# A change to a kernel

A Trainium2 kernel in raw Bass. Each change is traced through the code before it is run; then its result is given, and at the end why.

## The inputs

From the reference program:

~~~python
D_MODEL = 1024
BATCH = 1
SEQ = 512
DEPTH = 2
CHUNK = 64
LN_EPS = 1e-5
GMLP_HEADS = 4
GMLP_WIDTH = D_MODEL
GMLP_HEAD_DIM = GMLP_WIDTH // GMLP_HEADS
GMLP_BLOCK = 128
POOL_WINDOWS = (2, 4, 8, 16)
POOL_GROUPS = len(POOL_WINDOWS)
POOL_WIDTH = D_MODEL
POOL_GROUP_DIM = POOL_WIDTH // POOL_GROUPS
EVEN_IN = 3 * GMLP_WIDTH + 2 * POOL_WIDTH
EVEN_MIX = GMLP_WIDTH + POOL_WIDTH
MLA_HEADS = 16
MLA_NOPE = 128
MLA_ROPE = 64
MLA_V = 128
MLA_Q_RANK = 256
MLA_KV_RANK = 128
MLA_WIDTH = MLA_HEADS * MLA_V
ODD_IN = MLA_Q_RANK + MLA_KV_RANK + MLA_ROPE + MLA_WIDTH
ROPE_THETA = 10000.0
Q_BLOCK = 128
ATTN_SCALE = (MLA_NOPE + MLA_ROPE) ** -0.5
DEEPNORM_ALPHA = (2.0 * DEPTH) ** 0.25
DEEPNORM_BETA = (8.0 * DEPTH) ** -0.25
N_EVEN = (DEPTH + 1) // 2
N_ODD = DEPTH // 2
D_MIX = D_MODEL
D_RET = D_MIX // 2
D_SB = D_MIX - D_RET
RET_HEADS = 4
RET_HEAD_DIM = D_RET // RET_HEADS
SB_HEADS = 8
SB_HEAD_DIM = D_SB // SB_HEADS
ROPE_BASE = 10000.0
EPS = 1e-6
ADA_SCALE = 0.2
def setup_inputs(seed=0):
    out = dict(first_inputs(seed))
    for name, value in second_inputs(seed + 1).items():
        if name != "x":
            out[name + "_2"] = value
    return out
def setup_inputs(seed=0):
    import zlib
    import numpy as np
    out = dict(_drawn_inputs(seed))
    spreads = {}
    factors = {'ada_b': 8.0,
     'gmlp_norm_g': 8.0,
     'gmlp_norm_b': 8.0,
     'gmlp_bs': 8.0,
     'pool_b': 8.0,
     'pool_scale': 4.383,
     'mla_q_norm_g': 8.0,
     'mla_kv_norm_g': 8.0,
     'norm_g_2': 8.0,
     'b_ada_2': 3.576,
     'final_g_2': 2.809}
    for name, (base, spread) in spreads.items():
        noise = np.random.default_rng([zlib.crc32(name.encode()), seed]).standard_normal(out[name].shape)
        drawn = base * np.exp(spread * noise) if base else spread * noise
        out[name] = __import__('jax').numpy.asarray(drawn.astype(out[name].dtype))
    for name, factor in factors.items():
        out[name] = (out[name] * factor).astype(out[name].dtype)
    return out
~~~

## The kernel

This version passes the check below. Parts that the changes do not touch are left out, as marked.

~~~python
import itertools
from contextlib import ExitStack
import numpy as np
import concourse.bass as bass
from concourse import mybir
F32 = mybir.dt.float32
F32R = mybir.dt.float32r
I32 = mybir.dt.int32
ALU = mybir.AluOpType
ACT = mybir.ActivationFunctionType
AX = mybir.AxisListType
P = 128
D = 1024
S = 512
# ... lines 15 to 33 left out
HALF_BLOCKS = 4
ITEMS = 2 * HALF_BLOCKS + DC - HALF_BLOCKS
# ... lines 36 to 65 left out
def plan_steps():
# ... lines 67 to 112 left out
    def border(l, last):
        ln, both = l < 3, l == 2
# ... lines 115 to 122 left out
        def blocks(part):
            steps.append(dict(op="blocks" if l < 4 else "final", l=l, part=part))
# ... lines 125 to 127 left out
        s, rho = column_sums(0)
# ... lines 129 to 131 left out
        if both:
            steps.append(dict(op="stat_bcast", **rho))
            out_half(1, at[2], at[3])
        left = dict(s=s["stat"], rho=both and rho["stat"])
# ... lines 136 to 138 left out
        blocks(0)
        steps[-1].update(left)
        steps.append(dict(op="out_add", l=l - 1, last=last[-1:], half=1))
        blocks(1)
# ... lines 143 to 145 left out
        s, rho = column_sums(1)
        right = dict(s=s["stat"], rho=both and rho["stat"])
# ... lines 148 to 150 left out
        if both:
            steps.append(dict(op="fours", l=l, items=range(3, 4)))
            steps.append(dict(op="stat_bcast", **rho))
        if l < 4:
            steps.append(dict(op="fours", l=l, items=range({1: 3, 2: 4, 3: 2}[l], ITEMS)))
        blocks(2)
        steps[-1].update(right, left_rho=left["rho"])
# ... lines 158 to 190 left out
    steps.append(dict(op="mixb_split", part=range(6)))
    steps.append(dict(op="out_early"))
    pool_mm(3)
    steps.append(dict(op="mixb_split", part=(6, 7), T=T))
# ... lines 195 to 243 left out
    for l in (2, 3):
        base = 8 * (l - 2)
        norm = None
        for u in range(8):
# ... lines 248 to 280 left out
            if u == 7:
                steps.append(dict(op="mix_split", l=l, high=range(2), low=range(4)))
            chunk("VT", None, l=l, u=u, g=base + u, tmp=u >= SP_PAIRS, cast=u >= SP_PAIRS)
            after_tile(T)
            if u == 7:
                steps.append(dict(op="mix_split", l=l, high=range(2, 6), low=range(4, 6)))
# ... lines 287 to 289 left out
        def out_part(*part):
            steps.append(dict(op="out_part", l=l, T=T, C=C, part=part))
# ... lines 292 to 297 left out
        steps.append(dict(op="mix_split", l=l, high=(6,), low=(6,)))
# ... lines 299 to 305 left out
        steps.append(dict(op="mix_split", l=l, high=(7,), low=(7,)))
# ... lines 307 to 316 left out
def build(nc, wt, adat, colst, matst, rmatst, xt, pos, wst, bst, poolt, decayt, rot, out):
# ... lines 318 to 327 left out
    with ExitStack() as ctx:
        def sem(name):
            return ctx.enter_context(nc.semaphore(name))
# ... lines 331 to 390 left out
        sum1 = place("sum1", [P, S], F32)
# ... lines 392 to 476 left out
        bank = ctx.enter_context(nc.psum_tensor("bank", [P, 8, S], F32))
# ... lines 478 to 506 left out
        lower_done = sem("lower_done")
        seen_done = sem("seen_done")
        chunk_full = sem("chunk_full")
        chunk_taken = sem("chunk_taken")
        post_done = sem("post_done")
        val_done = sem("val_done")
        cast_done = sem("cast_done")
        cols_done = sem("cols_done")
        first_full = sem("first_full")
        first_cols = sem("first_cols")
        ada_half = sem("ada_half")
        h_t = sem("h_t")
        h_hi_done = sem("h_hi_done")
        h_v_done = sem("h_v_done")
        h_lo_done = sem("h_lo_done")
        left_full = sem("left_full")
        left_done = sem("left_done")
        x_new = sem("x_new")
        sums_done = sem("sums_done")
        last_sq = sem("last_sq")
        sq_part_done = sem("sq_part_done")
        gains_done = sem("gains_done")
        gain_part_done = sem("gain_part_done")
# ... lines 530 to 535 stand in the diff
        str_done = sem("str_done")
        stb_done = sem("stb_done")
        stb_scale = sem("stb_scale")
        v_var_done = sem("v_var_done")
        v_sd_done = sem("v_sd_done")
        rows_full = sem("rows_full")
        rb_done = sem("rb_done")
        ws_done = sem("ws_done")
        sv_full = sem("sv_full")
        sv_taken = sem("sv_taken")
        pad_done = sem("pad_done")
        mixb_hi_done = sem("mixb_hi_done")
        mixb_lo_done = sem("mixb_lo_done")
        ang_done = sem("ang_done")
        trig_done = sem("trig_done")
        sq_done = sem("sq_done")
        qk_val = sem("qk_val")
        qk_hi = sem("qk_hi")
        qk_lo = sem("qk_lo")
        fin_done = sem("fin_done")
        out_done = sem("out_done")
        sc_full = sem("sc_full")
        max_done = sem("max_done")
# ... lines 559 to 666 left out
        def cols_full(si):
            return sum(d["lhs"] != "derived" for d in stats[:si + 1])
        def split_with(T):
            if T in spare_tiles:
                return []
            if T + 1 in spare_tiles:
                return [T + 2]
            tiles = [T + 1] if T + 1 < NT else []
            return tiles + [T + 2] if T + 2 in spare_tiles else tiles
        LEFT, RIGHT, ALL = slice(0, S // 2), slice(S // 2, S), slice(0, S)
        HALVES = (LEFT, RIGHT)
        def columns(d):
            return slice(0, NB) if d["half"] is None else slice(2 * d["half"], 2 * d["half"] + 2)
        BLOCK = [(k, tok) for tok in HALVES for k in range(HALF_BLOCKS)] + [(k, ALL) for k in range(HALF_BLOCKS, DC)]
        MIX_ORDER = [4, 5, 6, 7, 0, 1, 2, 3]
        av_parts = av_both[:].rearrange("p b e (x r) -> p b (e x) r", r=64)
        av_high, av_low = av_parts[:, :, 0:4:3, :], av_parts[:, :, 1:3, :]
        H_T_BASE = {1: 0, 2: ITEMS, 3: 2 * ITEMS}
        RET_UNIT = [8 * (r // RH) + SP_PAIRS + r % RH for r in range(2 * RH)]
        HEAD_CHUNK = tile_done[head_tile - 1][1]
        stats = [d for d in steps if d["op"] == "stat_cols"]
        RET_INDEX = {d["stat"]: i for i, d in enumerate(d for d in stats if d["lhs"] == "ret2")}
# ... lines 689 to 694 stand in the diff
        kinds = [d for d in steps if d["op"] == "chunk"]
        Y_CHUNK = {d["g"]: d["C"] for d in kinds if d["kind"] == "Y" and d["e"] == 1}
        AG_CHUNK = {d["g"]: d["C"] for d in kinds if d["kind"] == "AG"}
        PAIRED = {d["C"] for d in kinds if (d["kind"], d.get("h"), d.get("c")) == ("V", 0, 0)}
        FOURS = {d["C"]: kinds[i:i + 4] for i, d in enumerate(kinds) if (d["kind"], d.get("n", d.get("u"))) in
                 (("QC", 0), ("AQ", 0))}
        IN_FOURS = {C + i for C in FOURS for i in range(4)}
        BORDER_FOUR = dict(zip((1, 2, 3), FOURS.values()))
        OUT0_FIRST = next(d for d in kinds if d["kind"] == "OUT0")
        OUT1_FIRST = next(d for d in kinds if d["kind"] == "OUT1")
        OUT1_EARLY = 6
        FIRST_TURN = {d["l"]: d for d in kinds if d["kind"] == "VT" and d["u"] == 0}
        OUT3_SECOND = next(d for d in kinds if d["kind"] == "OUT3" and d["n"] == 2)
        OUT3_EARLY = 4
        ENTRY_REDUX = next(d["C"] for d in kinds if d["kind"] == "redux" and d["units"] == GROUPS[3])
        QC_CHUNK = min(d["C"] for d in kinds if d["kind"] == "QC")
        XB_LAST = max(d["C"] for d in kinds if d["kind"] == "XB")
        SPLIT_POST = {d["C"]: d["post"] for d in kinds if d["kind"] in ("AQ", "AK", "VT") and d["u"] < SP_PAIRS}
        LAST_IN_HALVES = [d for d in kinds if d.get("halves")]
        HALF_COUNT = {d["C"]: i + 1 for i, d in enumerate(LAST_IN_HALVES)}
        CHUNK_BANK, RIGHT_BANK, BEFORE_IN_BANK, last_in = {}, {}, {}, {}
        for d in kinds:
# ... lines 717 to 745 left out
        before = None
# ... lines 747 to 756 left out
        def _(sp):
# ... lines 758 to 813 left out
            for half, tok in enumerate(HALVES):
                for n in range(DC):
                    sp.wait_ge(fin_done, DC * half + n + 1)
                    sp.dma_start(out[:, n, tok], outf[:, n, tok]).then_inc(out_done, 16)
            sp.wait_ge(out_done, 32 * DC)
        @block.tensor
        def _(pe):
# ... lines 821 to 848 left out
            def fours(l, items):
# ... lines 850 to 856 left out
                def product(d, k, tok, start, stop):
                    T, a = d["T"], k * HD + d["sub"] * P
                    return mm3(bank[:, CHUNK_BANK[d["C"]], tok], w_hi[wb[T]][:, a:a + P], w_lo[wb[T]][:, a:a + P],
                               h_hi[:, k, tok], h_lo[:, k, tok], start, stop)
                rounds = [j for j in items if BLOCK[j][0] < FOUR_ROUNDS]
                for j in rounds:
                    k, tok = BLOCK[j]
                    pe.wait_ge(h_lo_done, H_BASE[l] + j + 1)
                    for d in order:
# ... lines 866 to 872 left out
                        product(d, k, tok, j == 0, False)
                if ITEMS - 1 in items:
                    for d in four:
                        for k in range(FOUR_ROUNDS, DC):
                            pe.wait_ge(h_lo_done, H_BASE[l] + ITEMS - DC + k + 1)
# ... lines 878 to 880 left out
            def out_half(d):
                tok = HALVES[d["half"]]
                for c, k in d["pairs"]:
# ... lines 884 to 896 left out
                    dst = bank[:, (RIGHT_BANK if d["half"] else CHUNK_BANK)[C], tok]
                    ins = mm3(dst, w_hi[wb[T]][:, a:a + P], w_lo[wb[T]][:, a:a + P], rh[:, f_in, tok],
                              rl[:, f_in, tok], first, final)
# ... lines 900 to 908 left out
            def last_sums(l, half):
                blocks = (2 * half, 2 * half + 1)
# ... lines 911 to 917 left out
                for i, part in enumerate((sum2, sum1)):
                    for b in blocks:
                        pe.matmul(bank[:, 7, NB * i + b:NB * i + b + 1], part[:, b * P:(b + 1) * P], ones[:, 0:1],
# ... lines 921 to 927 left out
                for b in blocks:
# ... lines 929 to 931 left out
                for b in blocks:
# ... lines 933 to 954 left out
            def out_part(d):
                T, C = d["T"], d["C"]
                for i in d["part"]:
# ... lines 958 to 1166 left out
            for d in steps:
# ... lines 1168 to 1200 left out
                elif op == "out_part":
                    if d["l"] == 3 and d["part"] == (DC - 1,):
# ... lines 1203 to 1205 left out
                elif op == "stat_cols":
                    lhs, si = d["lhs"], d["stat"]
                    column = ones[:, 0:1]
                    blocks = [slice(b * P, (b + 1) * P) for b in range(NB)]
# ... lines 1210 to 1213 left out
                    elif lhs == "squares":
# ... lines 1215 to 1217 left out
                        for b in (2 * d["half"], 2 * d["half"] + 1):
                            pe.matmul(bank[:, 7, b:b + 1], sum2[:, blocks[b]], column, start=b == 0, stop=False,
                                      skip_group_check=True)
                        pe.wait_ge(last_sq, squares_counted(d["border"] - 1, d["half"]) - 1)
                        for b in (2 * d["half"], 2 * d["half"] + 1):
                            pe.matmul(bank[:, 7, b:b + 1], sum1[:, blocks[b]], column, start=False, stop=False,
                                      skip_group_check=True)
                        pe.wait_ge(last_sq, squares_counted(d["border"] - 1, d["half"]))
                        for b in (2 * d["half"], 2 * d["half"] + 1):
                            ins = pe.matmul(bank[:, 7, b:b + 1], sqr[:, blocks[b]], column, start=False, stop=True,
                                            skip_group_check=True)
                    else:
                        if lhs in ("q2", "kv2"):
                            pe.wait_ge(sq_done, 1 if lhs == "q2" else 2)
                        else:
                            r = RET_INDEX[si]
# ... lines 1234 to 1237 left out
                        for b in range(NB):
                            ins = pe.matmul(bank[:, 7, b:b + 1], src[:, blocks[b]], column, start=True, stop=True)
                    ins.then_inc(stc_done, 1)
                elif op == "stat_bcast":
                    pe.wait_ge(str_done, d["stat"] + 1)
                    columns = range(NB) if d["half"] is None else (2 * d["half"], 2 * d["half"] + 1)
                    if d["half"] == 1:
                        if d["border"] == 4:
                            pe.wait_ge(fin_done, DC)
                        elif d["border"] == 2 and d["lhs"] == "sums":
                            pe.wait_ge(ln_t, HALF_BLOCKS)
# ... lines 1249 to 1256 left out
                    ins.then_inc(stb_done, 1)
# ... lines 1258 to 1353 left out
        def _(act):
            link = chain(act, "act")
            def split_tile(T):
                n = early_columns(T)
                act.wait_ge(w_landed[wb[T]], landed[T])
                j = T - head_tile
                if 2 <= j < MH // 2:
                    act.wait_ge(ql_full, 2 * (j - 1))
                elif j == MH // 2:
                    act.wait_ge(v_full, 2 * (j - 1))
                else:
                    wait_tile_done(act, before_in[T])
                act.activation(w_hi[wb[T]][:, 0:n], w_raw[wb[T]][:, 0:n], ACT.Copy).then_inc(w_hi_done, 1)
            def split_late(T, c):
                act.wait_ge(v_full, 2 * (T - head_tile - 1))
                act.activation(w_hi[wb[T]][:, c], w_raw[wb[T]][:, c], ACT.Copy).then_inc(uv_hi_done, 1)
            def high(l, j):
                k, tok = BLOCK[j]
                t = x[:, k, tok] if l == 1 else tmp[:, j % 2, tok]
                act.wait_ge(h_t, H_T_BASE[l] + j + 1)
                act.activation(h_hi[:, k, tok], t, ACT.Identity, scale=h_scale[:, l, k:k + 1],
                               bias=h_shift[:, l, k:k + 1]).then_inc(h_hi_done, 1)
            def stream(k):
                j = k + HALF_BLOCKS
                act.wait_ge(h_v_done, H_BASE[1] + j + 1)
                act.wait_ge(h_hi_done, H_BASE[1] + j + 1)
                act.activation(x[:, k, :], x[:, k, :], ACT.Identity, scale=col("ln_g", k),
# ... lines 1381 to 1390 stand in the diff
                    if part == 0:
                        affine(0)
                        affine(1)
                        high(2, 0)
                        affine(2)
                    elif part == 1:
                        high(2, 1)
                        affine(3)
# ... lines 1399 to 1406 stand in the diff
                    return
                for j in (range(0, 3), range(3, HALF_BLOCKS), range(HALF_BLOCKS, ITEMS))[part]:
                    high(l, j)
                    if l == 1 and j >= 2 * HALF_BLOCKS:
                        k = 2 * (j - 2 * HALF_BLOCKS)
                        stream(k)
                        stream(k + 1)
            def split_heads(d):
                kind, src = d["kind"], bank[:, CHUNK_BANK[d["C"]], :]
                if kind == "VT":
                    wait_unit_out(act, d["g"] - 1)
                    ins = act.activation(av_high, src.rearrange("p (b e r) -> p b e r", b=NB, e=2), ACT.Copy)
                else:
                    wait_unit_scores(act, d["g"] - 1)
                    for e in range(2):
                        own, other = slice(64 * e, 64 * e + 64), slice(64 - 64 * e, P - 64 * e)
                        if kind == "AK":
                            ins = act.activation(k_both[own, e, :], src[own, :], ACT.Copy)
                        else:
                            act.activation(q_dup[own, e, :], src[own, :], ACT.Copy, scale=0.125)
                            ins = act.activation(q_dup[other, e, :], src[own, :], ACT.Copy, scale=0.125)
                ins.then_inc(chunk_taken, 1)
            def chunk(d):
# ... lines 1430 to 1447 left out
                func, scale, bias = ACT.Copy, 1.0, 0.0
# ... lines 1449 to 1484 left out
            act.activation(rmats[:, 0:3, :].rearrange("p a b -> p (a b)"), rmats_raw[:, 0:3 * P],
                           ACT.Copy).then_inc(masks_done, 1)
            v_count = 0
            for d in steps:
# ... lines 1489 to 1497 left out
                        act.activation(v_sd[:], v_mv[:, :, 1], ACT.Sqrt, bias=col("eps", 0)).then_inc(v_sd_done, 1)
                elif op == "stat_cols":
                    c = columns(d)
                    act.wait_ge(stv_done, d["stat"] + 1)
                    act.activation(st_sd[:, c], st_var[:, c], ACT.Sqrt,
                                   bias=eps_ln[:] if d["mean"] else eps_rho[:] if d["lhs"] == "derived" else
                                   col("eps", d["eps"])).then_inc(sts_done, 1)
                elif op == "h" and d["l"] == 0:
                    for k in range(DC):
                        act.wait_ge(first_cols, k // 4 + 1)
                        act.wait_ge(x_landed[k // 2], 16)
                        act.activation(h_hi[:, k, :], x[:, k, :], ACT.Identity, scale=h_scale[:, 0, k:k + 1],
                                       bias=h_shift[:, 0, k:k + 1]).then_inc(h_hi_done, 1)
                elif op == "out_add":
                    l, half = d["l"], d["half"]
                    tok = HALVES[half]
                    act.wait_ge(sums_done, l + 1)
                    for c in d["last"]:
                        if half == 0:
                            act.wait_ge(left_done, HALF_COUNT[c["C"]])
                        else:
                            act.wait_ge(post_done, c["post"])
# ... lines 1520 to 1526 stand in the diff
                        act.activation(mixb_hi[:, n, :], park[:, n, :], ACT.Copy).then_inc(mixb_hi_done, 1)
                elif op == "trig":
                    act.wait_ge(ang_done, 1)
                    act.activation(sin1[:], ang[:, 1, :], ACT.Sin, scale=col("inv", 1)).then_inc(trig_done, 1)
                    act.wait_ge(ang_done, 2)
                    act.activation(cos1[:], ang[:, 2, :], ACT.Sin).then_inc(trig_done, 1)
                elif op == "head_entry":
                    act.wait_ge(qr_full, 1)
                    act.activation(qr_f[:], bank[:, 5, :], ACT.Copy).then_inc(qr_taken, 1)
                    act.wait_ge(qn_full, 1)
                    act.activation(qn_hi[:], bank[:, 7, :], ACT.Copy).then_inc(qn_hi_done, 1)
                    act.wait_ge(qr_val, 1)
                    for e in range(2):
                        r = slice(64 * e, 64 * e + 64)
                        act.activation(q_rot[0][e][r, :], rope_y[r, :], ACT.Copy).then_inc(qr_hi_done, 1)
                    act.wait_ge(ql_full, 1)
                    act.activation(ql_hi[:], bank[:, 7, :], ACT.Copy).then_inc(ql_hi_done, 1)
                    split_tile(splits_in(-1))
                elif op == "head":
                    t = d["h"]
                    here, ahead, before = 0 <= t < MH, t + 1 < MH, 0 <= t - 1 < MH
                    def exp(i):
# ... lines 1549 to 1557 left out
                    def copy_turned(i):
# ... lines 1559 to 1563 left out
                        act.activation(pT[:, 0:i + 1, i * P:(i + 1) * P],
                                       bank[:, bk, c0:c0 + (i + 1) * P].rearrange("p (a b) -> p a b", b=P),
                                       ACT.Copy).then_inc(t_taken, 1)
                    def copy_values(half):
# ... lines 1568 to 1571 left out
                        act.activation(v_tok[half][:].rearrange("p b d -> p (b d)"), bank[:, 5, :],
                                       ACT.Copy).then_inc(v_taken, 1)
                    def high_query():
                        act.wait_ge(qn_full, t + 2)
                        act.wait_ge(ql_full, t + 1)
                        act.activation(qn_hi[:], bank[:, 7, :], ACT.Copy).then_inc(qn_hi_done, 1)
                    T = splits_in(t)
                    def cast_rope(j):
# ... lines 1580 to 1582 left out
                        for e in range(2):
                            r = slice(64 * e, 64 * e + 64)
                            act.activation(q_rot[j % 2][e][r, :], rope_y[r, :], ACT.Copy).then_inc(qr_hi_done, 1)
# ... lines 1586 to 1597 left out
                    if rope_pair_at(t) is not None:
# ... lines 1599 to 1601 left out
                        act.activation(qr_f[:], bank[:, 5, :], ACT.Copy).then_inc(qr_taken, 1)
# ... lines 1603 to 1614 left out
                    if ahead and here:
                        act.wait_ge(ql_full, t + 2)
                        act.wait_ge(sc_full, NB * (t + 1))
                        act.activation(ql_hi[:], bank[:, 7, :], ACT.Copy).then_inc(ql_hi_done, 1)
# ... lines 1619 to 1630 left out
                elif op == "att_scores":
                    r = RH * (d["l"] - 2) + d["u"] - SP_PAIRS
                    for i in range(3):
                        n = (S, S, 2 * P)[i]
                        act.wait_ge(rs_val, 3 * r + i + 1)
                        act.activation(sp_hi[:, i, 0:n], sp_f[:, i, 0:n], ACT.Copy).then_inc(rs_hi_done, 1)
                elif op == "mix_split":
                    l = d["l"]
                    act.wait_ge(chunk_full, AG_CHUNK[8 * (l - 2) + 7] + 1)
                    for i in d["high"]:
                        k = MIX_ORDER[i]
                        act.wait_ge(mixf_done, 8 * (l - 2) + i + 1)
                        act.activation(h_hi[:, k, :], mixf[:, k, :], ACT.Copy).then_inc(m_hi_done, 1)
                elif op == "att_out" and d["u"] < SP_PAIRS:
                    act.wait_ge(ao_full, SP_PAIRS * (d["l"] - 2) + d["u"] + 1)
                    act.activation(o_other[0:64, :], bank[64:P, 2, :], ACT.Copy).then_inc(ao_other, 1)
                    act.activation(o_other[64:P, :], bank[0:64, 3, :], ACT.Copy).then_inc(ao_other, 1)
                elif op == "att_mid":
                    u, l = d["u"], d["l"]
                    if u < SP_PAIRS:
                        s = SP_PAIRS * (l - 2) + u
                        for i in range(5):
                            act.wait_ge(turned_full, 5 * s + i + 1)
                            act.activation(sp_hi[:, i, :], bank[:, 2 + i, :], ACT.Copy).then_inc(a_hi_done, 1)
# ... lines 1655 to 1661 left out
        def _(dve):
            link = chain(dve, "dve")
            def split_tile(T):
                n = early_columns(T)
                dve.wait_ge(w_hi_done, T + 1)
                dve.tensor_tensor(w_lo[wb[T]][:, 0:n], w_raw[wb[T]][:, 0:n], f(w_hi[wb[T]][:, 0:n]),
                                  ALU.subtract).then_inc(w_lo_done, 1)
            def split_late(T, c):
                dve.wait_ge(uv_hi_done, T - head_tile - 1)
                dve.tensor_tensor(w_lo[wb[T]][:, c], w_raw[wb[T]][:, c], f(w_hi[wb[T]][:, c]),
                                  ALU.subtract).then_inc(uv_lo_done, 1)
# ... lines 1673 to 1729 left out
            def chunk(d):
# ... lines 1731 to 1750 left out
                elif kind == "V":
# ... lines 1752 to 1763 left out
                    for i in range(2):
                        ins = dve.tensor_scalar(vn[:, h % 2, 2 * c + i, :], t[:, i * HD:(i + 1) * HD],
                                                v_mv[:, i, 0:1], v_rs[:, i:i + 1], ALU.subtract, ALU.mult)
# ... lines 1767 to 1769 left out
                elif kind == "Z":
# ... lines 1771 to 1773 left out
                    ins = dve.tensor_tensor(mixa_lo[:, n, :], park[:, n, :], f(mixa_hi[:, n, :]), ALU.subtract)
                elif kind == "XB":
# ... lines 1776 to 1790 left out
                    ins = dve.scalar_tensor_tensor(pooled[:, g % 2, n % 2, :], cur[:, PAD:], 1.0 / win,
                                                   src[:, PAD:], ALU.mult, ALU.subtract)
# ... lines 1793 to 1804 left out
                elif kind in ("OUT2", "OUT3"):
                    if n == 0:
                        dve.wait_ge(x_new, DC + ITEMS)
# ... lines 1808 to 1810 left out
                elif kind == "VT" and d["u"] < SP_PAIRS:
                    ins = dve.tensor_tensor(av_low, bank[:, CHUNK_BANK[C], :].rearrange("p (b e r) -> p b e r", b=NB, e=2),
                                            f(av_high), ALU.subtract)
                elif kind in ("AQ", "AK") and d["u"] < SP_PAIRS:
                    for e in range(2):
                        own, other = slice(64 * e, 64 * e + 64), slice(64 - 64 * e, P - 64 * e)
                        if kind == "AK":
                            ins = dve.tensor_tensor(k_both[other, e, :], bank[own, CHUNK_BANK[C], :], f(k_both[own, e, :]),
                                                    ALU.subtract)
                        else:
                            ins = dve.scalar_tensor_tensor(q_low[own, e, :], bank[own, CHUNK_BANK[C], :], 0.125,
                                                           f(q_dup[own, e, :]), ALU.mult, ALU.subtract)
                elif kind in ("AQ", "AK"):
# ... lines 1824 to 1828 left out
                    ins = dve.tensor_tensor(lo, rot_y[:], f(hi), ALU.subtract)
                elif kind == "VT":
                    dve.wait_ge(cast_done, d["cast"] + 1)
                    ins = dve.tensor_tensor(av_lo[:].rearrange("p b r -> p (b r)"), t,
                                            f(av_hi[:].rearrange("p b r -> p (b r)")), ALU.subtract)
                ins.then_inc(post_done, 1)
            def out_add(d):
                l, half = d["l"], d["half"]
                tok = HALVES[half]
                for c in d["last"]:
                    C, n = c["C"], c["n"]
                    if half == 0:
                        dve.wait_ge(left_full, HALF_COUNT[C])
                    else:
                        dve.wait_ge(chunk_full, C + 1)
                    dve.wait_ge(post_done, (c if half else d["last"][0])["post"] - 1)
                    g = 8 * (3 * l + 2) + n
                    weight = gate[:, l, n:n + 1] if l < 2 else mod[:, g:g + 1]
                    dst = (RIGHT_BANK if half else CHUNK_BANK)[C]
                    dve.scalar_tensor_tensor(x[:, n, tok], bank[:, dst, tok], weight, x[:, n, tok], ALU.mult,
                                             ALU.add).then_inc(post_done if half else left_done, 1)
            def low(l, j):
                k, tok = BLOCK[j]
                dve.wait_ge(h_hi_done, H_BASE[l] + j + 1)
                dve.wait_ge(h_v_done, H_BASE[l] + j + 1)
                dve.tensor_tensor(h_lo[:, k, tok], tmp[:, 2 + j % 2, tok], f(h_hi[:, k, tok]),
                                  ALU.subtract).then_inc(h_lo_done, 1)
            def plain(l, j, si):
                k, tok = BLOCK[j]
                if j in (0, HALF_BLOCKS):
                    dve.wait_ge(stb_scale, 2 * l - 1 + (j > 0))
                link(dve.tensor_tensor(x[:, k, tok], x[:, k, tok], bank[:, 6, tok], ALU.mult))
                if j in (0, HALF_BLOCKS):
# ... lines 1862 to 1867 stand in the diff
                    dve.wait_ge(stb_done, si + 1)
                if l == 2:
                    dve.wait_ge(x_new, DC + j + 1)
                dve.tensor_tensor(tmp[:, j % 2, tok], x[:, k, tok], bank[:, 4 if l == 2 else 6, tok],
                                  ALU.mult).then_inc(h_t, 1)
            def blocks(d):
                l, part, si, rho = d["l"], d["part"], d["s"], d["rho"]
                if l == 2 and part == 0:
                    plain(2, 0, si)
                    derived_root(rho)
                    plain(2, 1, si)
                    scaled(2, 0, rho)
                    plain(2, 2, si)
                    low(2, 0)
                elif l == 2 and part == 1:
                    scaled(2, 1, rho)
                    plain(2, 3, si)
                    low(2, 1)
                    scaled(2, 2, rho)
                elif l == 2:
                    low(2, 2)
                    scaled(2, 3, d["left_rho"])
# ... lines 1890 to 1900 stand in the diff
                    dve.memset(f(q_low[64:P, 0, :]), 0.0)
                    dve.memset(f(q_low[0:64, 1, :]), 0.0)
                else:
                    turn = plain if l == 1 else scaled
                    if part == 0:
                        turn(l, 0, si)
                        turn(l, 1, si)
                        low(l, 0)
                        turn(l, 2, si)
                    elif part == 1:
                        low(l, 1)
                        turn(l, 3, si)
                        low(l, 2)
                    else:
                        low(l, 3)
                        turn(l, 4, si)
                        for j in range(5, ITEMS):
                            turn(l, j, si)
                            low(l, j - 1)
                        low(l, ITEMS - 1)
            def final(d):
                half = d["part"] // 2
                tok = HALVES[half]
                dve.wait_ge(stb_done, d["s"] + 1)
                for n in (range(5), range(5, DC), range(DC))[d["part"]]:
                    dve.scalar_tensor_tensor(outf[:, n, tok], x[:, n, tok], col("final_g", n), bank[:, 6, tok],
                                             ALU.mult, ALU.mult).then_inc(fin_done, 1)
            def h_low(k):
                dve.wait_ge(h_hi_done, k + 1)
                dve.wait_ge(h_v_done, k + 1)
                dve.tensor_tensor(h_lo[:, k, :], tmp[:, 2 + k % 2, :], f(h_hi[:, k, :]),
                                  ALU.subtract).then_inc(h_lo_done, 1)
# ... lines 1933 to 1951 left out
            def statistics(d):
                si, w, c = d["stat"], 1.0 / d["width"], columns(d)
                def held(i):
                    return bank[:, 7, NB * i + c.start:NB * i + c.stop]
                dve.wait_ge(stc_done, cols_full(si))
# ... lines 1957 to 1964 left out
                if d["mean"]:
# ... lines 1966 to 1968 left out
                    dve.tensor_tensor(var, var, sq, ALU.subtract).then_inc(stv_done, 1)
                    if d["border"] == 2:
                        dve.scalar_tensor_tensor(p, mean, gain_sum[:, 1:2], held(3), ALU.mult, ALU.add)
                        link(dve.scalar_tensor_tensor(u, mean, gain_sum[:, 0:1], held(2), ALU.mult, ALU.subtract))
# ... lines 1973 to 1976 left out
                dve.wait_ge(sts_done, si + 1)
# ... lines 1978 to 1982 left out
            def derived_root(si):
                c = columns(stats[si])
                dve.wait_ge(sts_done, si + 1)
                dve.reciprocal(st_rho[:, c], st_sd[:, c]).then_inc(str_done, 1)
            def angles():
# ... lines 1988 to 1992 left out
                for dst, turn, more in ((a1, 0.0, 0.0), (a2, 0.25, HALF_PI)):
                    link(dve.tensor_scalar(rope_t[:], a0, INV_2PI, turn, ALU.mult, ALU.add))
                    link(dve.tensor_scalar(rope_t[:], rope_t[:], ROUND, None, ALU.add))
                    link(dve.tensor_scalar(rope_t[:], rope_t[:], ROUND, None, ALU.subtract))
# ... lines 1997 to 2015 left out
            def rope_low(j, e):
# ... lines 2017 to 2019 left out
                dve.tensor_tensor(rot[other, :], rope_y[r, :], f(rot[r, :]), ALU.subtract).then_inc(qr_lo_done, 1)
            def head(t):
# ... lines 2022 to 2024 left out
                def low_query():
                    dve.wait_ge(qn_hi_done, t + 2)
                    dve.tensor_tensor(qn_lo[:], bank[:, 7, :], f(qn_hi[:]), ALU.subtract).then_inc(qn_lo_done, 1)
# ... lines 2028 to 2051 left out
                if ahead and here:
                    dve.wait_ge(ql_hi_done, t + 2)
                    dve.tensor_tensor(ql_lo[:], bank[:, 7, :], f(ql_hi[:]), ALU.subtract).then_inc(ql_lo_done, 1)
# ... lines 2055 to 2081 left out
            for d in steps:
# ... lines 2083 to 2119 left out
                elif op == "mixb_split":
                    for n in d["part"]:
                        dve.wait_ge(mixb_hi_done, n + 1)
                        dve.tensor_tensor(mixb_lo[:, n, :], park[:, n, :], f(mixb_hi[:, n, :]),
                                          ALU.subtract).then_inc(mixb_lo_done, 1)
# ... lines 2125 to 2139 left out
                elif op == "blocks":
                    blocks(d)
# ... lines 2142 to 2170 left out
                elif op == "q_norm":
                    dve.wait_ge(stb_done, d["s"] + 1)
# ... lines 2173 to 2175 left out
                    for c in range(2):
                        dve.wait_ge(qk_hi, c + 1)
                        dve.tensor_tensor(qc_lo[:, c, :], qkv[:, c, :], f(qc_hi[:, c, :]),
                                          ALU.subtract).then_inc(qk_lo, 1)
                elif op == "kv_norm":
                    dve.wait_ge(stb_done, d["s"] + 1)
# ... lines 2182 to 2185 left out
                    dve.tensor_tensor(kv_lo[:], kv_f[:], f(kv_hi[:]), ALU.subtract).then_inc(qk_lo, 1)
                elif op == "k_rope":
                    rope(qkv[:, 3, :], cos1[:], sin1[:], rope_t[:], rope_y[:], 32, qk_val)
                    dve.wait_ge(qk_hi, 4)
                    dve.tensor_tensor(kr_lo[:], rope_y[:], f(kr_hi[:]), ALU.subtract).then_inc(qk_lo, 1)
                elif op == "head_entry":
# ... lines 2192 to 2194 left out
                    dve.tensor_tensor(qn_lo[:], bank[:, 7, :], f(qn_hi[:]), ALU.subtract).then_inc(qn_lo_done, 1)
# ... lines 2196 to 2198 left out
                    dve.tensor_tensor(ql_lo[:], bank[:, 7, :], f(ql_hi[:]), ALU.subtract).then_inc(ql_lo_done, 1)
# ... lines 2200 to 2228 left out
                elif op == "att_scores":
# ... lines 2230 to 2241 left out
                    for i in range(3):
                        n = (S, S, 2 * P)[i]
                        dve.wait_ge(rs_hi_done, 3 * r + i + 1)
                        dve.tensor_tensor(sp_lo[:, i, 0:n], sp_f[:, i, 0:n], f(sp_hi[:, i, 0:n]),
                                          ALU.subtract).then_inc(rs_lo_done, 1)
                elif op == "att_mid" and d["u"] < SP_PAIRS:
                    s = SP_PAIRS * (d["l"] - 2) + d["u"]
                    dve.wait_ge(turned_full, 5 * (s + 1))
                    for i in range(5):
                        dve.wait_ge(a_hi_done, 5 * s + i + 1)
                        dve.tensor_tensor(sp_lo[:, i, :], bank[:, 2 + i, :], f(sp_hi[:, i, :]),
                                          ALU.subtract).then_inc(a_lo_done, 1)
# ... lines 2254 to 2263 left out
                elif op == "ret_norm":
                    k = d["u"] - SP_PAIRS
                    g = 8 * (d["l"] - 2) + d["u"]
                    dve.wait_ge(stb_done, d["s"] + 1)
# ... lines 2268 to 2271 left out
                elif op == "mix_split":
                    l = d["l"]
                    for i in d["low"]:
                        k = MIX_ORDER[i]
                        dve.wait_ge(m_hi_done, DC * (l - 2) + i + 1)
                        dve.tensor_tensor(h_lo[:, k, :], mixf[:, k, :], f(h_hi[:, k, :]),
                                          ALU.subtract).then_inc(m_lo_done, 1)
                elif op == "late_low":
                    for t in split_with(d["T"]):
                        split_tile(t)
                    if d["ada"]:
                        ada_pieces(d["T"])
                elif op == "final":
                    final(d)
        @block.gpsimd
        def _(pool):
            link = chain(pool, "pool")
            def cast(dst, src):
                return pool.tensor_scalar(dst, src, 1.0, None, ALU.mult)
            def sums(n, mean):
                if mean:
                    if n == 0:
                        link(pool.tensor_scalar(sum1[:], x[:, 0, :], 1.0, None, ALU.mult))
                    else:
                        link(pool.tensor_tensor(sum1[:], sum1[:], x[:, n, :], ALU.add))
                if n == 0:
                    link(pool.tensor_tensor(sum2[:], x[:, 0, :], x[:, 0, :], ALU.mult))
                else:
                    link(pool.tensor_tensor(sqr[:], x[:, n, :], x[:, n, :], ALU.mult))
                    ins = pool.tensor_tensor(sum2[:], sum2[:], sqr[:], ALU.add)
                    if n == (DC - 2 if mean else DC - 3):
# ... lines 2303 to 2308 stand in the diff
            pool.tensor_scalar(strict, f(upper), -1.0, 1.0, ALU.mult, ALU.add).then_inc(lower_done, 1)
            for d in steps:
                op = d["op"]
                if op in ("att_scores", "att_scores2") and d["u"] < SP_PAIRS:
                    s = SP_PAIRS * (d["l"] - 2) + d["u"]
                    if s == 0 and op == "att_scores":
                        pool.wait_ge(lower_done, 1)
                    for t in range(3) if op == "att_scores" else range(3, 5):
                        at = sorted(c0 // P + i for _, i, c0 in Z_TILES[t])
                        blocks = beta[:, t, :].rearrange("p (b r) -> p b r", r=P)
                        blocks = blocks[:, at[0]:at[-1] + 1:max(at[-1] - at[0], 1), :]
                        pool.wait_ge(keep_done, 5 * s + t + 1)
                        pool.tensor_tensor(blocks, blocks, strict.unsqueeze(1).broadcast_to([P, len(at), P]),
                                           ALU.mult).then_inc(seen_done, 1)
                if op == "chunk":
                    kind, C, l = d["kind"], d["C"], d.get("l", 0)
                    if "cast" in d and d.get("u", SP_PAIRS) >= SP_PAIRS:
                        if "val" in d:
                            pool.wait_ge(val_done, d["val"] + 1)
                        else:
                            pool.wait_ge(chunk_taken, taken(C + 1))
                        t = tmp[:, d["m"] % 4, :]
                        if kind == "Z":
# ... lines 2332 to 2339 left out
                    if kind[:3] == "OUT" and not d.get("halves"):
                        pool.wait_ge(post_done, d["post"])
                        sums(d["n"], l < 2)
                elif op == "att_out" and d["u"] < SP_PAIRS:
                    pool.wait_ge(ao_sum, 2 * (SP_PAIRS * (d["l"] - 2) + d["u"] + 1))
                    pool.wait_ge(chunk_taken, taken(AG_CHUNK[d["g"]] + 1))
                    pool.tensor_tensor(mixf[:, RH + d["u"], :], o_sum[:], ag[:, d["g"] % 2, :],
                                       ALU.mult).then_inc(mixf_done, 1)
                elif op == "mixb_split":
                    pool.wait_ge(chunk_full, XB_LAST + 1)
                    for n in () if "T" in d else d["part"]:
                        pool.wait_ge(post_done, post_of["Y", 0, n, 0])
                        cast(mixb_hi[:, n, :], park[:, n, :]).then_inc(mixb_hi_done, 1)
                elif op == "h" and d["l"] == 0:
                    for k in range(DC):
                        pool.wait_ge(first_cols, k // 4 + 1)
                        pool.wait_ge(x_landed[k // 2], 16)
                        if k >= 2:
                            pool.wait_ge(h_lo_done, k - 1)
                        pool.tensor_scalar(tmp[:, 2 + k % 2, :], x[:, k, :], h_scale[:, 0, k:k + 1],
                                           h_shift[:, 0, k:k + 1], ALU.mult, ALU.add).then_inc(h_v_done, 1)
                elif op == "blocks":
                    l = d["l"]
# ... lines 2363 to 2368 stand in the diff
                        if j >= 2:
                            pool.wait_ge(h_lo_done, H_BASE[l] + j - 1)
                        pool.tensor_scalar(tmp[:, 2 + j % 2, tok], t, h_scale[:, l, k:k + 1],
                                           h_shift[:, l, k:k + 1], ALU.mult, ALU.add).then_inc(h_v_done, 1)
                elif op == "q_norm":
                    for c in range(2):
                        pool.wait_ge(qk_val, c + 1)
                        cast(qc_hi[:, c, :], qkv[:, c, :]).then_inc(qk_hi, 1)
                elif op == "kv_norm":
                    pool.wait_ge(qk_val, 3)
                    cast(kv_hi[:], kv_f[:]).then_inc(qk_hi, 1)
                elif op == "k_rope":
                    pool.wait_ge(qk_val, 4)
                    cast(kr_hi[:], rope_y[:]).then_inc(qk_hi, 1)
                elif op == "head":
                    t = d["h"]
                    if 0 <= t - 2 < MH:
                        pool.wait_ge(o_taken, t - 1)
                        cast(mixc_hi[:, t - 2, :], sz[:, t - 2, :]).then_inc(mc_hi_done, 1)
                        pool.wait_ge(mc_hi_done, t - 1)
                        pool.tensor_tensor(mixc_lo[:, t - 2, :], sz[:, t - 2, :], f(mixc_hi[:, t - 2, :]),
                                           ALU.subtract).then_inc(mc_lo_done, 1)
                    if rope_pair_at(t) is not None:
# ... lines 2392 to 2498 left out
~~~

## The check

Each version is built for the chip and then run in the instruction-level simulator with its race detector on. The run must end, and the outputs must be finite and agree with the reference within bounds. A version can fail by a data race, a semaphore race, a deadlock, NaN or inf, wrong values, a read of memory that it has not written, or a refusal by the build. The simulator fills memory that was never written with NaN and refuses most reads of bytes that still belong to an earlier tile. The race detector takes semaphore waits and drains, with what follows from them, as order. Queue order serves between TensorE's matmuls and transposes, except in the row-tile case below; on another engine it does not order a compute instruction's write after an earlier compute instruction's read, whatever the distance. It also counts as data races, when nothing orders them, two engines on one PSUM bank and 32-partition quadrant, reads included; two matmuls from different row tiles of one tiling mode into one bank and quadrant; and two Pool instructions in which different Q7 cores both read or both write the same 16 partitions, the cores being counted from each operand's start partition. A wait on an engine's compute instruction covers its earlier compute instructions. Most reads of SBUF or PSUM bytes last written under another tensor's name are refused, padding included.

## Change 1, to the kernel above

~~~diff
--- before.py
+++ after.py
@@ -530,6 +530,9 @@
         gain_full = sem("gain_full")
         gain_sum_done = sem("gain_sum_done")
         ln_t = sem("ln_t")
+        mr_copied = sem("mr_copied")
+        ln_scaled = sem("ln_scaled")
+        ln_moved = sem("ln_moved")
         stc_done = sem("stc_done")
         stv_done = sem("stv_done")
         sts_done = sem("sts_done")
@@ -689,6 +692,7 @@
         RET_STAT = {i: s for s, i in RET_INDEX.items()}
         LEFT_STAT = {(d["border"], d["lhs"]): d["stat"] for d in stats if d["half"] == 0}
         H_BASE = {0: 0, 1: DC, 2: DC + ITEMS, 3: DC + 2 * ITEMS}
+        FIRST_MOVED = 6
         X_NEW = {1: 0, 2: DC}
         def squares_counted(l, half):
             return 2 * l + half + 1 if l < 2 else 4 * l - 2 + 2 * half
@@ -1381,10 +1385,13 @@
                                bias=col("ln_b", k)).then_inc(x_new, 1)
             def affine(j):
                 k, tok = BLOCK[j]
-                act.wait_ge(ln_t, j + 1)
+                if j < FIRST_MOVED:
+                    act.wait_ge(ln_t, j + 1)
+                else:
+                    act.wait_ge(ln_moved, j - FIRST_MOVED + 1)
                 act.activation(x[:, k, tok], x[:, k, tok], ACT.Identity, scale=col("ln_g", DC + k),
                                bias=col("ln_b", DC + k)).then_inc(x_new, 1)
-            def blocks(l, part):
+            def blocks(l, part, si):
                 if part == 0:
                     act.wait_ge(cols_done, l)
                 if l == 2:
@@ -1399,8 +1406,12 @@
                         high(2, 2)
                     else:
                         high(2, 3)
+                        act.wait_ge(stb_done, si + 1)
+                        act.activation(sum1[:], bank[:, 5, :], ACT.Copy).then_inc(mr_copied, 1)
                         affine(4)
-                        for j in range(5, ITEMS):
+                        affine(5)
+                        high(2, 4)
+                        for j in range(FIRST_MOVED, ITEMS):
                             affine(j)
                             high(2, j - 1)
                         high(2, ITEMS - 1)
@@ -1520,7 +1531,7 @@
                         dst = sqr if c["n"] == DC - 1 else sum1
                         act.activation(dst[:, tok], x[:, c["n"], tok], ACT.Square).then_inc(last_sq, 1)
                 elif op == "blocks":
-                    blocks(d["l"], d["part"])
+                    blocks(d["l"], d["part"], d["s"])
                 elif op == "mixb_split" and "T" in d:
                     for n in d["part"]:
                         act.wait_ge(post_done, post_of["Y", 0, n, 0])
@@ -1862,6 +1873,9 @@
                     dve.wait_ge(stb_done, si + 1)
                 dve.tensor_tensor(x[:, k, tok], x[:, k, tok], bank[:, 5, tok],
                                   ALU.subtract).then_inc(h_t if l == 1 else ln_t, 1)
+            def lifted(j):
+                k, tok = BLOCK[j]
+                dve.tensor_tensor(x[:, k, tok], x[:, k, tok], bank[:, 6, tok], ALU.mult).then_inc(ln_scaled, 1)
             def scaled(l, j, si):
                 k, tok = BLOCK[j]
                 if j in (0, HALF_BLOCKS):
@@ -1890,11 +1904,12 @@
                     plain(2, 4, si)
                     derived_root(rho)
                     low(2, 3)
-                    for j in range(5, ITEMS):
-                        plain(2, j, si)
+                    plain(2, 5, si)
+                    scaled(2, 4, rho)
+                    for j in range(FIRST_MOVED, ITEMS):
+                        lifted(j)
+                        low(2, j - 2)
                         scaled(2, j - 1, rho)
-                        if j >= 6:
-                            low(2, j - 2)
                     low(2, ITEMS - 2)
                     scaled(2, ITEMS - 1, rho)
                     low(2, ITEMS - 1)
@@ -2303,6 +2318,12 @@
                         ins.then_inc(sums_done, 1)
                     else:
                         link(ins)
+            def moved(j):
+                k, tok = BLOCK[j]
+                if j == FIRST_MOVED:
+                    pool.wait_ge(mr_copied, 1)
+                pool.wait_ge(ln_scaled, j - FIRST_MOVED + 1)
+                pool.tensor_tensor(x[:, k, tok], x[:, k, tok], sum1[:, tok], ALU.subtract).then_inc(ln_moved, 1)
             pool.wait_ge(const_in, 16)
             pool.tensor_tensor(upper, ident, strict, ALU.add).then_inc(upper_done, 1)
             pool.wait_ge(upper_done, 1)
@@ -2363,6 +2384,8 @@
                     if d["part"] == 0:
                         pool.wait_ge(cols_done, l)
                     for j in (range(0, 3), range(3, HALF_BLOCKS), range(HALF_BLOCKS, ITEMS))[d["part"]]:
+                        if l == 2 and FIRST_MOVED <= j + 1 < ITEMS:
+                            moved(j + 1)
                         k, tok = BLOCK[j]
                         t = x[:, k, tok] if l == 1 else tmp[:, j % 2, tok]
                         pool.wait_ge(h_t, H_T_BASE[l] + j + 1)
~~~

### Trace

1. The hunks in order.
- Semaphores `mr_copied`, `ln_scaled` and `ln_moved` are added.
- `FIRST_MOVED = 6` is added.
- ACT `affine(j)` waits `ln_moved` instead of `ln_t` for j >= 6, and `blocks` takes `si`.
- ACT `blocks` for l == 2, part 2 gains a copy of PSUM bank 5 into `sum1`.
- The ACT call site passes `d["s"]`.
- DVE gains `lifted(j)`: x times bank 6, incrementing `ln_scaled`.
- The DVE l == 2, part 2 sequence is reordered, with `lifted` replacing `plain` for j = 6..11.
- Pool gains `moved(j)`: x minus `sum1`, incrementing `ln_moved`.
- The Pool `blocks` loop calls `moved(j + 1)` for l == 2.

2. Indices. `HALF_BLOCKS` = 4 and `ITEMS` = 8 + 8 - 4 = 12. BLOCK items 0..3 are k 0..3 LEFT, 4..7 are k 0..3 RIGHT, and 8..11 are k 4..7 ALL. Part 2 covers j = 4..11. Pool calls `moved` at j = 5..10, so `moved(6)` to `moved(11)`: six calls. `lifted(6)` to `lifted(11)` is also six, and `affine(6)` waits `ln_moved` 1, up to `affine(11)` waiting 6. The counts agree. `ln_t` now ends at 6 (plain 0..5); `affine(5)` waits 6. The printed PE wait on `ln_t` is `HALF_BLOCKS` = 4, which is reached.

3. Could the new order deadlock?
DVE: low 2, scaled 3, plain 4, derived_root, low 3, plain 5, scaled 4, then per j: lifted j, low j-2, scaled j-1.
ACT: high 3, copy, affine 4, affine 5, high 4, affine 6, high 5, and so on.
Pool: h_v 4, moved 6, h_v 5, moved 7, and so on.
- First trip, j = 6: scaled 4 needs `x_new` DC+5 from affine 4, which needs `ln_t` 5 from plain 4; met. lifted 6 has no wait. low 4 needs high 4 (after affine 5, `ln_t` 6 from plain 5; met) and h_v 4, which needs scaled 4 and low 2; met. scaled 5 needs affine 5; met.
- Middle trip, j = 8: lifted 8; low 6 needs high 6, behind affine 7, which needs moved 7. moved 7 stands at Pool j = 6 and needs lifted 7, already issued. h_v 6 needs scaled 6, issued in trip 7. scaled 7 needs affine 7; met.
- Last, j = 11: low 9 needs high 9, behind affine 10 and moved 10. low 10 needs high 10, behind affine 11, moved 11 and lifted 11. All are earlier in their queues. scaled 11 and low 11 follow.
There is no cycle.

4. Is `tmp` reused too early? scaled j writes `tmp[:, j % 2, tok]`, last read by high j-2 and Pool j-2. In the loop scaled j-1 follows low j-2, hence also low j-3, which waits `h_hi_done` and `h_v_done` for j-3. For scaled 4, low 2 stands before it; for scaled 5, low 3. Pool writes `tmp[:, 2 + j % 2]` after `h_lo_done` for j-2. These close.

5. Does x pass safely between engines? lifted j on DVE increments `ln_scaled`; Pool waits j-5, subtracts and increments `ln_moved`; ACT waits it and increments `x_new`; scaled waits `x_new` DC+j+1. Each read-modify-write is ordered by a completion semaphore. The Pool operands are both SBUF (`x`, `sum1`), which is legal, since Pool cannot touch PSUM; the bank 5 copy to `sum1` exists for that.

6. Who else uses `sum1`? PE reads it for the border's column sums. The ACT copy waits `stb_done, si + 1`, which follows `stc_done`, the statistics and `str_done`, hence follows those matmuls. Its next ACT writer among the printed lines is the Square in a later `out_add`. It needs products of this border's h values, after Pool reached h_v 11, past `moved(11)`. Pool `sums` writes `sum1` only when `l < 2`. This closes.

7. The copy as a PSUM access. The line `act.wait_ge(stb_done, si + 1)` is followed by `act.activation(sum1[:], bank[:, 5, :], ACT.Copy).then_inc(mr_copied, 1)`. It reads all 128 partitions of bank 5. What does DVE do with bank 5 around then? `plain(2, 4, si)` runs `link(...)` on bank 6, then `dve.wait_ge(stb_done, si + 1)`, then subtracts `bank[:, 5, tok]`. `plain(2, 5, si)` reads bank 5 again. Both engines read the same bank in all four quadrants.

8. Is the copy ordered against those reads?
- Copy before plain 4: DVE would need to wait on `mr_copied` or on something ACT does after the copy. Only Pool waits `mr_copied`. The ACT increment after the copy that DVE first waits on is `x_new` DC+5 in scaled 4, which follows both plains.
- low 3 waits `h_hi_done` for 3, which is ACT's high 3, before the copy; it gives nothing for plain 5.
- plain before copy: ACT would need `ln_t` 5 or 6 before the copy. Its waits there are `h_t` for item 3 (scaled 3, which precedes plain 4 on DVE) and `stb_done`. The `ln_t` waits stand in affine 4 and affine 5, after the copy.
So neither direction is ordered for plain 4 or plain 5. Both engines are released on the same event, `stb_done` reaching `si + 1`, so overlap is likely in time too.

9. Does that count? The check names two engines on one PSUM bank and quadrant as a data race, reads included. The Trainium skill's PSUM page says ScalarE-read with VectorE-read on one bank and quadrant raises `PSUM_COLLISION`, and colliding readers mostly get wrong data. Column ranges do not help, as disjoint columns of one bank still collide.

10. Remaining places. `lifted` reads bank 6 while ACT reads only bank 5, so that pair is clean. Scaled reads bank 4, again a different bank. PE's bank 5 and 6 writes precede the `stb_done` increment; later PE writers of those banks lie partly in lines left out and are not judged. Pool's operands are full-partition, so each Q7 core stays on its own 16 partitions.

11. Weighing. Counts, deadlock freedom, `tmp`, x and `sum1` all close. The fault is the ACT copy of bank 5 beside DVE's plain 4 and plain 5 reads, with no semaphore in either direction on any schedule. The forecast is a data race through a PSUM bank conflict, met before any later value could go wrong.

Verdict before the run: it fails with a data race (chance of passing: 4 in 100).

### Result

The version failed with a data race.

~~~text
PsumBankConflict: PSUM bank conflict (core 0): DVE READ(bank) and the earlier Activation READ(bank) both use PSUM bank 5, partitions 0-31, and nothing orders them: the earlier instruction is Activation instruction #404 and engine DVE is only synchronized with Activation instructions through #401.
Prior Instruction I-9405 : ACT Activation wait:S[stb_done]>=7 out=[dt.float32@sum1_99_set:[[512, 128], [1, 512]]] in=[dt.float32@bank_set+2560:[[4096, 128], [1, 512]], 0, 1, 0] func=ActivationFunctionType.Copy  update:S[mr_copied]++1
Current Instruction I-12230 : DVE TensorTensor wait:S[stb_done]>=7 out=[dt.float32@x_95_set+256:[[4096, 128], [1, 256]]] in=[dt.float32@x_95_set+256:[[4096, 128], [1, 256]], dt.float32@bank_set+2816:[[4096, 128], [1, 256]]] op=AluOpType.subtract  update:S[ln_t]++1
~~~

## Trying a fix

Step 8 found it. Activation #404 is the copy waiting `stb_done` >= 7; the DVE subtract is `plain(2, 4, si)`: `x_95_set+256` is k 0 RIGHT, `bank_set+2816` bank 5 RIGHT. Placing the copy behind `affine(5)`, whose `ln_t` wait reaches 6, orders both plains.

~~~diff
--- before.py
+++ after.py
@@ -1407,8 +1407,8 @@
                     else:
                         high(2, 3)
+                        affine(4)
+                        affine(5)
                         act.wait_ge(stb_done, si + 1)
                         act.activation(sum1[:], bank[:, 5, :], ACT.Copy).then_inc(mr_copied, 1)
-                        affine(4)
-                        affine(5)
                         high(2, 4)
                         for j in range(FIRST_MOVED, ITEMS):
~~~

The copy now follows plain 4 and plain 5, and DVE reads no bank 5 afterwards before `low(2, 4)`, which waits for ACT's later `high(2, 4)`. `affine(4)` and `affine(5)` need only `ln_t`, and `mr_copied` still rises before `affine(6)` needs `moved(6)`, so no cycle appears. Counts stay the same. The remaining risk is a second fault in left-out lines, such as a later PE writer of bank 5 or another wait on `ln_t`. Chance of passing: 86 in 100.

The patched version passed the check.

The run confirms that with the copy behind `affine(5)` no conflict is left in the simulator; the patched version was not run on a chip. It is a cure: `ln_t` at 6 orders both plains before the copy, and `high(2, 4)` behind the copy orders DVE's work from `low(2, 4)` on. Given up are the overlap of the copy with those plains and its place ahead of two affines. The kept `stb_done` wait is implied by `ln_t`. The check found no other fault in the patched version.

## Why change 1 failed

The rule is in the check's text: two engines on one PSUM bank and quadrant, reads included, must be ordered. Before the change, the printed l == 2 code had DVE alone reading bank 5 at this point, so there was no second reader to order. The Trainium skill's PSUM page reports ScalarE and VectorE reads colliding with an error and mostly wrong data, so on the chip the copy or the subtract could get wrong data whenever the two overlap; this kernel on a chip is not run.

The trace in hindsight. Step 8 decided it. The message names one pair, the copy and plain 4; plain 5's exposure rests on the code. Recounted: six `lifted`, six `moved`, and `ln_t` ending at 6 all hold. The patched version keeps those counts and the DVE order, so its pass settles in the simulator the doubts of steps 3 to 6 about deadlock, `tmp`, x and `sum1` for its own ACT order, which differs in the place of the copy. Step 6 reasons past left-out PE lines, and step 10 leaves later PE writers of banks 5 and 6 open; the simulator found no conflict there in the patched version.

To carry over. When a PSUM bank and quadrant gains an access from another engine, a read included, look for semaphore waits or drains that order it against every access of the other engines to that bank and quadrant, reads included; a wait by both on the same producer orders neither against the other.
